# A change to a kernel

A Trainium2 kernel in Tile. Each change is traced through the code before it is run; then its result is given, and at the end why.

## The inputs

From the reference program:

~~~python
D_MODEL = 1024
BATCH = 1
SEQ = 256
DEPTH = 2
CHUNK = 64
N_META = 16
CONV_WIDTH = 31
POOL_WINDOWS = (2, 4, 8, 16)
N_POOL_GROUPS = len(POOL_WINDOWS)
POOL_GROUP = D_MODEL // N_POOL_GROUPS
D_FF = 2816
N_EXPERTS = 8
TOP_K = 2
D_FF_EXPERT = 3584
N_MIX_A = (DEPTH + 1) // 2
N_MIX_B = DEPTH // 2
N_DENSE = (DEPTH + 1) // 2
N_MOE = DEPTH // 2
RMS_EPS = 1e-6
LN_EPS = 1e-5
kernel_name = "hybrid_conv_pool_moe_encoder"
_drawn_inputs = setup_inputs
def setup_inputs(seed: int = 0) -> dict:
    key = jax.random.key(seed)
    ks = iter(jax.random.split(key, 32))
    D = D_MODEL
    def nrm(shape, fan_in):
        return jax.random.normal(next(ks), shape, jnp.float32) * (fan_in ** -0.5)
    def gain(shape):
        return 1.0 + 0.05 * jax.random.normal(next(ks), shape, jnp.float32)
    def bias(shape):
        return 0.02 * jax.random.normal(next(ks), shape, jnp.float32)
    return {
        "x": jax.random.normal(next(ks), (BATCH, SEQ, D), jnp.float32),
        "meta_tokens": jax.random.normal(next(ks), (N_META, D), jnp.float32),
        "conv_w_pw1": nrm((N_MIX_A, D, 2 * D), D),
        "conv_b_pw1": bias((N_MIX_A, 2 * D)),
        "conv_w_dw": nrm((N_MIX_A, CONV_WIDTH, D), CONV_WIDTH),
        "conv_b_dw": bias((N_MIX_A, D)),
        "conv_ln_g": gain((N_MIX_A, D)),
        "conv_ln_b": bias((N_MIX_A, D)),
        "conv_w_pw2": nrm((N_MIX_A, D, D), D),
        "conv_b_pw2": bias((N_MIX_A, D)),
        "pool_w_group": nrm((N_MIX_B, N_POOL_GROUPS, POOL_GROUP, POOL_GROUP), POOL_GROUP),
        "pool_scale": gain((N_MIX_B, D)),
        "ffn_w_gate": nrm((N_DENSE, D, D_FF), D),
        "ffn_w_up": nrm((N_DENSE, D, D_FF), D),
        "ffn_w_down": nrm((N_DENSE, D_FF, D), D_FF),
        "moe_w_router": nrm((N_MOE, D, N_EXPERTS), D),
        "moe_w_gate": nrm((N_MOE, N_EXPERTS, D, D_FF_EXPERT), D),
        "moe_w_up": nrm((N_MOE, N_EXPERTS, D, D_FF_EXPERT), D),
        "moe_w_down": nrm((N_MOE, N_EXPERTS, D_FF_EXPERT, D), D_FF_EXPERT),
        "mix_norm_g": gain((DEPTH, D)),
        "ffn_norm_g": gain((DEPTH, D)),
        "final_norm_g": gain((D,)),
    }
def setup_inputs(seed=0):
    import zlib
    import numpy as np
    out = dict(_drawn_inputs(seed))
    spreads = {}
    factors = {'conv_ln_b': 3.159}
    for name, (base, spread) in spreads.items():
        noise = np.random.default_rng([zlib.crc32(name.encode()), seed]).standard_normal(out[name].shape)
        drawn = base * np.exp(spread * noise) if base else spread * noise
        out[name] = __import__('jax').numpy.asarray(drawn.astype(out[name].dtype))
    for name, factor in factors.items():
        out[name] = (out[name] * factor).astype(out[name].dtype)
    return out
~~~

## The kernel

This version passes the check below. Parts that the changes do not touch are left out, as marked.

~~~python
import numpy as np
import concourse.bass as bass
import concourse.tile as tile
from concourse import mybir
F32 = mybir.dt.float32
F32R = mybir.dt.float32r
BF16 = mybir.dt.bfloat16
I32 = mybir.dt.int32
U32 = mybir.dt.uint32
AF = mybir.ActivationFunctionType
OP = mybir.AluOpType
PSUM = bass.MemoryType.PSUM
D = 1024
SEQ = 256
META = 16
T = SEQ + META
KC = D // 128
# ... lines 18 to 21 left out
NE = 8
# ... lines 23 to 26 left out
LN_EPS = 1e-5
RAW, RAW_BUFS, MORE_RAW = 2048, 10, (3, 2)
UNIT, W_BUFS = 1024, 4
FIRST_AHEAD, NORM_AFTER, INTERLEAVED = 3, 3, 4
WARM = [18, 18, 16, 14, 20, 48, 106]
PE_TAPS = ((4, 14), (5, TAPS), (6, TAPS), (7, TAPS))
# ... lines 33 to 39 stand in the diff
POOL_AFTER = (2, 4, 6, 7)
COLS = {}
_o = 0
for _n, _w in (("b_pw1", 16), ("w_dw", KC * TAPS), ("b_dw", KC), ("ln_g", KC), ("ln_b", KC),
               ("b_pw2", KC), ("mix_g0", KC), ("mix_g1", KC), ("ffn_g0", KC), ("ffn_g1", KC),
               ("pool_scale", KC), ("w_router", KC * NE)):
    COLS[_n] = slice(_o, _o + _w)
    _o += _w
NSMALL = _o
class Weights:
    def __init__(self, nc, raw_pool, hi_pool, lo_pool, tiles):
        self.nc, self.raw_pool, self.hi_pool, self.lo_pool = nc, raw_pool, hi_pool, lo_pool
        self.tiles, self.units = tiles, []
        for i, (_, sizes, *plain) in enumerate(tiles):
            s = 0
            for j, n in enumerate(sizes):
                self.units.append((i, s, n, j in (plain[0] if plain else ())))
# ... lines 57 to 63 stand in the diff
            self.held = pool
            return
        src, sizes, *_ = self.tiles[self.loaded]
        src = src() if callable(src) else src
        pool = pool or self.raw_pool
        t = pool.tile([128, RAW], F32, name="raw")
        s = 0
        if self.loaded == len(self.tiles) - 1:
            parts = [(n, None) for n in sizes]
        for n, behind in parts or [(sum(sizes), None)]:
            self.nc.sync.dma_start(t[:, s:s + n], src[:, s:s + n])
            if behind:
                behind()
            s += n
        self.raw[self.loaded], self.home[self.loaded] = t, pool
        self.loaded += 1
    def hi(self, upto=None):
        end = len(self.units) if upto is None else min(upto, len(self.units))
        while self.n_hi < end:
            i, s, n, plain = self.units[self.n_hi]
            if not plain and self.room >= self.ahead:
                break
            self.room += not plain
            if plain:
                self.done[self.n_hi] = (self.raw[i][:, s:s + n],)
            else:
                hi = self.hi_pool.tile([128, UNIT], F32R, name="w_hi")
                lo = self.lo_pool.tile([128, UNIT], F32R, name="w_lo")
                self.nc.scalar.copy(hi[:, :n], self.raw[i][:, s:s + n])
                self.done[self.n_hi] = (hi[:, :n], lo[:, :n])
            self.n_hi += 1
    def first(self, n_units, width):
        for j in range(n_units):
# ... lines 97 to 100 left out
            for c in range(0, n, width):
                yield self.raw[i][:, s + c:s + c + width], hi[:, c:c + width], lo[:, c:c + width]
        self.n_hi = self.n_lo = self.room = n_units
        del self.raw[0]
        self.load(self.home[0])
    def lo(self):
        while self.n_lo < self.n_hi:
            i, s, n, plain = self.units[self.n_lo]
            if not plain:
                hi, lo = self.done[self.n_lo]
                self.nc.vector.tensor_sub(lo, self.raw[i][:, s:s + n], hi.bitcast(F32))
            self.n_lo += 1
            if not plain:
                self.read(i)
    def read(self, i):
# ... lines 116 to 122 stand in the diff
            self.load(p)
    def scratch(self):
        return self.held.tile([128, RAW], F32, name="raw")
    def next(self):
        self.used += 1
        assert self.used <= self.n_lo
        return self.done.pop(self.used - 1)
    def release(self, n=1):
        for _ in range(n):
            i, *_, plain = self.units[self.freed]
            self.freed += 1
            if plain:
                self.read(i)
            else:
                self.room -= 1
        self.hi()
def body(tc, xT, w_pw1, w_pw2, w_gu, w_dn, w_pool, m_gate, m_up, m_down, small, moe_g,
# ... lines 140 to 143 left out
    PE, ACT, DVE, POOL = nc.tensor, nc.scalar, nc.vector, nc.gpsimd
    ctx = ExitStack()
    def pool(stack, name, bufs=1, **kw):
        return stack.enter_context(tc.tile_pool(name=name, bufs=bufs, reuse_waits="tile", **kw))
    ctx.enter_context(tc.manual_schedule())
    consts = pool(ctx, "consts")
    raw_pool = pool(ctx, "raw", RAW_BUFS)
    hi_pool = pool(ctx, "whi", W_BUFS)
    lo_pool = pool(ctx, "wlo", W_BUFS)
# ... lines 153 to 166 left out
    tiles = []
# ... lines 168 to 183 left out
    expert_at = {}
# ... lines 185 to 197 left out
    W = Weights(nc, raw_pool, hi_pool, lo_pool, tiles)
    load_x(0)
    W.load(parts=[(256, lambda k=k: load_x(k)) for k in (2, 4, 6)] +
           [(256, None), (512, None), (512, None)])
    W.load(parts=[(1024, None)] * 2)
# ... lines 203 to 205 left out
    POOL.iota(diff, pattern=[[1, SEQ]], base=0, channel_multiplier=-1,
              allow_small_or_imprecise_dtypes=True)
    diff_m = dconsts.tile([META, META], F32)
    POOL.iota(diff_m, pattern=[[1, META]], base=META, channel_multiplier=-1,
              allow_small_or_imprecise_dtypes=True)
    slots = consts.tile([128, 128], F32)
    POOL.iota(slots, pattern=[[1, 128]], base=1, channel_multiplier=0,
              allow_small_or_imprecise_dtypes=True)
# ... lines 214 to 226 left out
    ident = iw[0][:, :128]
# ... lines 228 to 233 left out
    twice = consts.tile([128, SMALL_CAP], F32)
# ... lines 235 to 237 left out
    g1 = consts.tile([128, KC], F32)
    def table(func):
        ACT.activation(spare, eps[:, 0:1], func)
    def rsqrt(dst, ms, e, scratch, n, p=128, beside=None):
        ev = RMS_EPS if e == 0 else LN_EPS
        s = scratch.tile([p, n], F32, name="rs_s", bufs=1)
        ACT.activation(s, ms, AF.Sqrt, bias=eps[:p, e:e + 1])
        if beside:
            beside()
        r0 = scratch.tile([p, n], F32, name="rs_r", bufs=1)
        DVE.reciprocal(r0, s)
        t1 = scratch.tile([p, n], F32, name="rs_t", bufs=1)
        DVE.scalar_tensor_tensor(t1, r0, -0.5, r0, op0=OP.mult, op1=OP.mult)
        DVE.scalar_tensor_tensor(t1, ms, ev, t1, op0=OP.add, op1=OP.mult)
        DVE.scalar_tensor_tensor(dst, t1, 1.5, r0, op0=OP.add, op1=OP.mult)
# ... lines 253 to 256 left out
        PE.matmul(ps, lhsT=w[0], rhs=x[0], start=first, stop=False)
        PE.matmul(ps, lhsT=w[0], rhs=x[1], start=False, stop=False)
        PE.matmul(ps, lhsT=w[1], rhs=x[0], start=False, stop=last)
# ... lines 260 to 274 left out
        ps = psum.tile([128, T], F32, name="mm")
# ... lines 276 to 283 left out
    def square(src, **kw):
        sq = tmp.tile([128, T], F32, name="sq", bufs=3)
# ... lines 286 to 293 left out
        PE.matmul(ps, lhsT=mean, rhs=x, start=(n == 0), stop=(n == KC - 1))
    with ExitStack() as cs:
# ... lines 296 to 305 left out
        for (raw, hi, lo), k in zip(W.first(2, 256), range(0, 2 * KC, 2)):
# ... lines 307 to 363 left out
        waiting, n_glu = [], [0]
        def evacuate(ps):
            waiting.append(ps)
# ... lines 367 to 387 left out
        W.ahead = FIRST_AHEAD
# ... lines 389 to 414 left out
        while diags:
# ... lines 416 to 436 left out
            if ABOUT in done and not cm:
                cm.append(pstat.tile([128, T], F32, name="cm"))
# ... lines 439 to 480 left out
        ws = [blocks(W.next(), KC) for _ in range(4)]
# ... lines 482 to 518 left out
    with ExitStack() as cs:
# ... lines 520 to 549 left out
        def pool_products(g, between=None):
            wh, wl = blocks(W.next(), 2)
            ps = [ppool.tile([128, 256], F32, name="pt") for _ in range(2)]
            ps.append(ppool.tile([META, 256], F32, name="pm", bufs=1))
# ... lines 554 to 563 left out
        for s in range(2):
# ... lines 565 to 571 left out
            for m in range(KC):
# ... lines 573 to 585 left out
                if s == 1:
                    g = col("mix_g1", m)
                    if last:
                        sq = square(h[:, m])
# ... lines 590 to 605 left out
        scratch = psum.tile([128, T], F32, name="mm")[:, :128]
# ... lines 607 to 610 left out
        yh, yl = (t.rearrange("p k t -> p (k t)")[:, :2 * D].rearrange("p (b d) -> p b d", b=2)
                  for t in (xh, xl))
        def weigh(g, src):
            d = slice(g * 256, g * 256 + 256)
            for b in range(2):
                r, hi, lo = rst[:, b:b + 1], yh[:, b, d], yl[:, b, d]
                ACT.activation(hi, src[b], AF.Copy, scale=r)
                DVE.scalar_tensor_tensor(lo, src[b], r, hi.bitcast(F32), op0=OP.mult,
                                         op1=OP.subtract)
# ... lines 620 to 629 left out
    xth = res.tile([128, 2, D], F32R, name="xth", bufs=1)
    xtl = res.tile([128, 2, D], F32R, name="xtl", bufs=1)
    rc = res.tile([128, 2, NE], F32, name="rc")
    posm = res.tile([128, 2, NE], F32, name="posm")
    posq = res.tile([128, 2, NE], F32, name="posq")
    rcq = res.tile([128, 2, NE, 3], F32, name="rcq")
    facts = res.tile([128, NE, 3], F32, name="facts")
    at = res.tile([128, NE], I32, name="at")
# ... lines 638 to 641 left out
    ids_i = res.tile([128, NE - 1], I32, name="ids_i")
    cnt_i = res.tile([128, 1], I32, name="cnt_i")
    rt = pool(ctx, "rt")
    with ExitStack() as cs:
# ... lines 646 to 689 left out
        def token_squares(i):
            src = feature_part(i)[0]
            to = src if i < 2 else feature_part(1)[0]
# ... lines 693 to 733 left out
        for t in range(2):
            ps = pp[:, t * NE:t * NE + NE]
            PE.matmul(ps, lhsT=upto, rhs=sel[:, t], start=True, stop=(t == 0))
            if t:
                PE.matmul(ps, lhsT=ones, rhs=sel[:, 0], start=False, stop=True)
        DVE.tensor_mul(posm, pp[:, :2 * NE].rearrange("p (t e) -> p t e", t=2), sel)
        token_squares(1)
        pc = tr[0][:, 0, 512 - NE:]
        for t in range(2):
            PE.matmul(pc, lhsT=ones, rhs=sel[:, t], start=(t == 0), stop=(t == 1))
# ... lines 744 to 749 left out
    def factors_of_tokens(beside):
# ... lines 751 to 753 left out
        DVE.tensor_scalar(mst, mst, 1.0 / D, None, op0=OP.mult)
        rsqrt(rst, mst, 0, rt, 2, beside=beside)
# ... lines 756 to 758 left out
        DVE.tensor_mul(dl, dl, rst)
        ACT.activation(ex, dl, AF.Exp)
    n_rest = NE - 1
    X = mybir.AxisListType.X
    def squares_of(scratch, i, n):
        t = scratch[:, 64 + 64 * i:64 + 64 * i + n * n_rest ** 2]
# ... lines 765 to 771 stand in the diff
        DVE.tensor_tensor(cmp, key[:, None, 1:].to_broadcast(shape),
                          key[:, 1:, None].to_broadcast(shape), op=OP.is_ge)
        DVE.reduce_sum(place, cmp, axis=X)
        DVE.memset(place_of[:, 0:1], 0.0)
        DVE.tensor_copy(place_of[:, 1:], place)
        DVE.tensor_tensor(hot, place[:, None, :].to_broadcast(shape),
                          slots[:, :n_rest, None].to_broadcast(shape), op=OP.is_equal)
# ... lines 779 to 784 stand in the diff
                          op0=OP.add)
        DVE.reduce_max(most, counts, axis=X)
        DVE.tensor_copy(cnt_i, most)
    def by_place(dst, src, scratch):
        shape = [128, 2, n_rest, n_rest]
        hot, t = squares_of(scratch, 0, 1), squares_of(scratch, 1, 2)
        DVE.tensor_tensor(t, src[:, :, None, 1:].to_broadcast(shape), hot.to_broadcast(shape),
                          op=OP.mult)
        DVE.reduce_sum(dst[:, :, 1:], t, axis=X)
        DVE.tensor_copy(dst[:, :, 0:1], src[:, :, 0:1])
    def of_tokens():
        for t in range(2):
            DVE.tensor_copy(rcq[:, t, :, 0], rst[:, t:t + 1].to_broadcast([128, NE]))
            DVE.tensor_copy(rcq[:, t, :, 1], token[:, t:t + 1].to_broadcast([128, NE]))
    wt = rt.tile([128, 2, 2], F32, name="wt")
    def weights_of_tokens(scratch):
        den = rt.tile([128, 2], F32, name="den")
        DVE.tensor_scalar(den, ex, 1.0, None, op0=OP.add)
        DVE.reciprocal(wt[:, :, 0], den)
        DVE.tensor_mul(wt[:, :, 1], wt[:, :, 0], ex)
        for t in range(2):
            DVE.tensor_scalar(rc[:, t], oh[:, t, 0], wt[:, t, 0:1], None, op0=OP.mult)
            DVE.scalar_tensor_tensor(rc[:, t], oh[:, t, 1], wt[:, t, 1:2], rc[:, t],
                                     op0=OP.mult, op1=OP.add)
        by_place(rcq[:, :, :, 2], rc, scratch)
    def rows_of_tokens(scratch):
        small, room = (scratch[:, i * NE:(i + 1) * NE] for i in range(2))
        has, row = (scratch[:, 32 + 16 * i:48 + 16 * i].rearrange("p (t e) -> p t e", t=2)
                    for i in range(2))
        t4, t4b = (scratch[:, 64 + 32 * i:96 + 32 * i].rearrange("p (t k e) -> p t k e", t=2, k=2)
                   for i in range(2))
        r4, m4 = (scratch[:, 128 + 4 * i:132 + 4 * i].rearrange("p (t k) -> p t k", t=2)
                  for i in range(2))
        s2, s4 = [128, 2, NE], [128, 2, 2, NE]
        DVE.tensor_scalar(small, place_of, float(BIG), None, op0=OP.is_ge)
        DVE.tensor_scalar(room, small, float(SMALL_CAP - CAP), float(CAP), op0=OP.mult, op1=OP.add)
        DVE.tensor_tensor(has, posm, room[:, None].to_broadcast(s2), op=OP.is_le)
        DVE.tensor_tensor(room, room, place_of, op=OP.mult)
        DVE.scalar_tensor_tensor(room, small, float(BIG * (CAP - SMALL_CAP) - CAP), room,
                                 op0=OP.mult, op1=OP.add)
        DVE.scalar_tensor_tensor(row, posm, -1.0, room[:, None].to_broadcast(s2),
                                 op0=OP.add, op1=OP.add)
        DVE.tensor_scalar(small, place_of, float(BIG - 1), None, op0=OP.not_equal)
        DVE.tensor_tensor(has, has, small[:, None].to_broadcast(s2), op=OP.mult)
        DVE.tensor_tensor(t4, oh, has[:, :, None].to_broadcast(s4), op=OP.mult)
        DVE.reduce_sum(m4, t4, axis=X)
        DVE.tensor_tensor(t4b, t4, row[:, :, None].to_broadcast(s4), op=OP.mult)
        DVE.reduce_sum(r4, t4b, axis=X)
        DVE.tensor_copy(rows_at, r4)
        DVE.tensor_mul(share, wt, m4)
    dense.close()
# ... lines 836 to 843 stand in the diff
            if width < 128:
                to = to.rearrange("p (a s) -> p a s", s=width)
                slot = slot[:, None].to_broadcast([128, 128 // width, width])
            if base:
                DVE.tensor_scalar(to, slot, float(base), own, op0=OP.add, op1=OP.is_equal)
            else:
                DVE.tensor_scalar(to, slot, own, None, op0=OP.is_equal)
    def gathered(ps, P, kk, width):
        for i in range(2):
            n = 0
            for x in (xth, xtl):
                for t in range(2):
                    PE.matmul(ps[:, i * width:(i + 1) * width],
# ... lines 857 to 862 stand in the diff
            PE.transpose(ps[:, i * n:(i + 1) * n], rows[:n, (kk + i) * 128:(kk + i + 1) * 128],
                         ident[:n, :n])
        src = ps[:, :2 * n].rearrange("p (i n) -> p i n", i=2)
        ACT.copy(x[:, :, :n], src)
        if not plain:
            DVE.tensor_sub(x[:, :, n:], src, x[:, :, :n].bitcast(F32))
    class Expert:
        def __init__(self, q, ws, pm):
            self.q, self.ws, self.pm, self.small = q, ws, pm, q >= BIG
            self.of, self.width = ("s", SMALL_CAP) if self.small else ("b", CAP)
            self.r, self.c = facts[:, q, 0:1], facts[:, q, 2:3]
            self.x = {}
        def tile(self, shape, dtype, name, bufs=1):
            return self.ws.tile(shape, dtype, name=name + self.of, bufs=bufs)
        def chunk(self, kk):
            n = self.width
            plain = kk == PLAIN_AT and not self.small
            self.x[kk] = self.tile(*(([128, 2, n], F32) if plain else ([128, 2, 2 * n], F32R)),
                                   "x%d" % kk)
            return self.x[kk], plain
        def assign(self, pos):
            self.P = self.ws.tile([128, 2, 128], F32R, name="P", bufs=2)
            assign(self.P, self.q, 0, self.width, pos)
        def features(self, kk, bank):
            x, plain = self.chunk(kk)
            n = self.width
            gathered(bank, self.P, kk, n)
            for i in range(2):
                g, src = g1[:, kk + i:kk + i + 1], bank[:, i * n:(i + 1) * n]
                ACT.activation(x[:, i, :n], src, AF.Copy, scale=g)
            if not plain:
                for i in range(2):
# ... lines 895 to 913 stand in the diff
        def factored_sums(self):
            self.sums = self.tile([128, SMALL_CAP], F32, "sums")
            DVE.tensor_scalar(self.sums, twice, self.r, None, op0=OP.mult)
        def back(self):
            ps = self.pm.tile([128, 512], F32, name="m")
            for t in range(2):
                PE.transpose(ps[:, t * 128:(t + 1) * 128], self.P[:, t].bitcast(F32), ident)
            last_PT.append(self.tile([128, 256], F32R, "PT"))
            ACT.copy(last_PT[0], ps[:, :256])
    last_PT, own_rows, fetched_rows = [], [], []
    dram = pool(ctx, "rows", space=bass.MemoryType.DRAM)
    x_rows = dram.tile([SEQ, D], F32, name="x_rows")
    y_rows = dram.tile([(BIG - 1) * CAP + (NE - BIG) * SMALL_CAP, D], F32, name="y_rows")
    def keep_rows(py, q, small):
        to, n = own_rows[q % 2], SMALL_CAP if small else CAP
        start = (BIG - 1) * CAP + (q - BIG) * n if small else q * n
        def keep(s):
            dst = to[:n, s * 512:(s + 1) * 512]
# ... lines 932 to 934 left out
        return [lambda: keep(0), lambda: keep(1), lambda: None,
                lambda: nc.scalar.dma_start(y_rows[start:start + n], to[:n])]
    def scatter(py, c, PT, pm, ws):
        y = {}
        def weigh(s, names=("yh", "yl")):
            yh, yl = y[s] = [ws.tile([128, 512], F32R, name=n, bufs=1) for n in names]
            ACT.activation(yh, py[s], AF.Copy, scale=c)
            DVE.scalar_tensor_tensor(yl, py[s], c, yh.bitcast(F32), op0=OP.mult,
                                     op1=OP.subtract)
        def rows(ps, s, ts=(0, 1)):
# ... lines 945 to 949 left out
    with ExitStack() as cs:
        ws = pool(cs, "mw", 2)
        pm = pool(cs, "mpm", 2, space=PSUM)
# ... lines 953 to 955 left out
        side = []
# ... lines 957 to 965 left out
        def project(ps, x, small, mid=None, behind=()):
# ... lines 967 to 999 left out
        def flip_small(gu, e):
            n = SMALL_CAP
            ps = pm.tile([128, 512], F32, name="m")
            for a, t in enumerate(gu):
                for j in range(4):
                    c = (a * 4 + j) * n
                    PE.matmul(ps[:, c:c + n], lhsT=t[:, j * 128:(j + 1) * 128], rhs=e.sums,
                              start=True, stop=True)
            v = ws.tile([128, 4 * n], F32, name="v", tag="ut", bufs=1)
            ACT.activation(v, ps[:, :4 * n], AF.Silu)
            DVE.tensor_mul(v, ps[:, 4 * n:], v)
            t = ws.tile([128, 4, 2 * n], F32R, name="hs", tag="hh", bufs=1)
            split(t[:, :, :n], t[:, :, n:], v.rearrange("p (j c) -> p j c", j=4))
            return t
        def down(py, hT, small, f, mid=None):
            for i in range(8):
                s, j = divmod(i, 4)
                if j % 2 == 0:
                    wh, wl = blocks(W.next(), 2)
                a, *b = [hT[:, j]] if small else flipped(hT, j)
                ps = py[s]
                first, last = f == 0 and j == 0, f == FT - 1 and j == 3
                PE.matmul(ps, lhsT=a, rhs=wh[:, j % 2], start=first, stop=False)
                if b:
                    PE.matmul(ps, lhsT=b[0], rhs=wh[:, j % 2], start=False, stop=False)
                PE.matmul(ps, lhsT=a, rhs=wl[:, j % 2], start=False, stop=last)
                if j % 2:
# ... lines 1027 to 1043 stand in the diff
            def products(ps, xs, src, first, last):
                t = w[:, n_w[0] % 2]
                n_w[0] += 1
                nc.sync.dma_start(t, src)
                for i, a in enumerate(xs):
                    PE.matmul(ps, lhsT=a, rhs=t, start=first and i == 0,
                              stop=last and i == len(xs) - 1)
# ... lines 1051 to 1072 stand in the diff
                        DVE.scalar_tensor_tensor(ht, pu, cr[:, 0:1], ht, op0=OP.mult, op1=OP.mult)
                        flip(ht, hT)
                        for s in range(2):
                            for j in range(4):
                                products(py[s], [t.bitcast(F32) for t in flipped(hT, j)],
                                         tile_of(m_down, q, f, s)[:, j * 512:(j + 1) * 512],
                                         f == 0 and j == 0, f == FT - 1 and j == 3)
                    ps = pm.tile([128, 512], F32, name="m")
                    for t in range(2):
                        PE.transpose(ps[:, t * 128:(t + 1) * 128], P[:, t].bitcast(F32), ident)
# ... lines 1083 to 1094 stand in the diff
        def all_features():
            token_lo(2)
            banks = [p.tile([128, 512], F32, name=n) for p, n in (
                (pm, "m"), (pm, "m"), (pg_pool, "pg"), (pu_pool, "pu"))]
            for kk, bank in zip((0, 6, 2, 4), banks):
                experts[0].features(kk, bank)
# ... lines 1101 to 1133 stand in the diff
            if last:
                W.ahead = LAST_AHEAD
# ... lines 1136 to 1150 stand in the diff
                        tile = res.tile([128, 2, D], F32, name="rows", tag=tag, bufs=1)
# ... lines 1152 to 1161 stand in the diff
                    kept[t, k] = (fetched_rows, own_rows)[k][t]
                    POOL.indirect_dma_start(
                        out=kept[t, k], out_offset=None, in_=y_rows[:, :],
                        in_offset=bass.IndirectOffsetOnAxis(ap=rows_at[:, t, k:k + 1], axis=0))
                def add_kept(t, k):
                    DVE.scalar_tensor_tensor(yacc[:, t], kept[t, k], share[:, t, k:k + 1],
                                             yacc[:, t], op0=OP.mult, op1=OP.add)
                assert not side
                for t in range(2):
                    for k in range(2):
# ... lines 1172 to 1181 stand in the diff
                new = experts[after_of[n_step]]
                behind = [lambda kk=kk, new=new: new.fetched(kk) for kk in range(0, KC, 2)]
            pg = pg_pool.tile([128, 512], F32, name="pg")
            hT = []
            def turn():
                if prev:
                    t, p = prev[0], prev[1]
                    hT.append(flip_small(t, p) if p.small else flip(t, flip_tiles()))
            project(pg, e.x, e.small, turn)
            W.release()
            if e.small:
                ht = [ws.tile([128, 512], F32, name=n, bufs=1) for n in ("ht", "ut")]
                ACT.copy(ht[0], pg)
                if f == 0:
                    e.factored_sums()
            else:
                ht = ws.tile([128, 512], F32, name="ht", bufs=1)
                ACT.activation(ht, pg, AF.Silu, scale=e.r)
            W.lo()
            pu = pu_pool.tile([128, 512], F32, name="pu")
            behind = project(pu, e.x, e.small, None, behind)
            W.release()
            if e.small:
                ACT.copy(ht[1], pu)
            else:
                DVE.scalar_tensor_tensor(ht, pu, e.r, ht, op0=OP.mult, op1=OP.mult)
            W.lo()
            for piece in behind:
                piece()
            if prev:
                _, p, pf = prev
                if pf == 0:
                    py_of[p.of] = sums(p.of)
                py = py_of[p.of]
                if last:
                    last_T = [[t[:, i] for i in range(2)] for t in [
                        ws.tile([128, 2, 256], F32R, name="last_T", tag="x%db" % k, bufs=1)
                        for k in (0, 2)]]
                down(py, hT[0], p.small, pf, (lambda: flip(ht, last_T)) if last else None)
                if pf == FT - 1:
                    side[:0] = keep_rows(py, p.q, p.small)
            prev = ht, e, f
        assert not side
        weigh, rows = scatter(py, experts[BIG - 1].c, last_PT[0], pm, ws)
        sq = ws.tile([128, 2, 2], F32, name="sq", bufs=1)
        r = ws.tile([128, 2], F32, name="r", bufs=1)
        junk = ws.tile([128, 512], F32, name="junk", tag="ht", bufs=1)
        cols = [slice(s * 512, s * 512 + 512) for s in range(2)]
        sums_of = {}
        def put(s):
            sums_of[s] = [p.tile([128, 512], F32, name=n)
                          for p, n in (((pg_pool, "pg"), (pu_pool, "pu")),
                                       ((py_pool, "pys0"), (py_pool, "pys1")))[s]]
            rows(sums_of[s], s)
        def add(s, t):
            y = yacc[:, t, cols[s]]
            DVE.tensor_add(y, sums_of[s][t], y)
# ... lines 1239 to 1247 stand in the diff
                    table(AF.Sqrt)
                wh, wl = blocks(W.next(), 2)
                x = [flipped(last_T, j + i) for i in range(2)]
                for i in range(2):
                    for p in range(2):
                        PE.matmul(py[s], lhsT=x[i][p], rhs=wh[:, i], start=False, stop=False)
                if s and j:
                    put(0)
                for i in range(2):
                    PE.matmul(py[s], lhsT=x[i][0], rhs=wl[:, i], start=False,
                              stop=j == 2 and i == 1)
                beside()
            if s:
                add(0, 0)
                add(0, 1)
# ... lines 1263 to 1285 stand in the diff
    chunks = lambda a: c(a.reshape(-1, 128).T)
    x = np.concatenate([i["meta_tokens"], i["x"][0]], axis=0)
    a = {}
    a["xT"] = c(x.reshape(T, KC, 128).transpose(2, 1, 0))
    w = i["conv_w_pw1"][0].reshape(KC, 128, 2, KC, 128)
# ... lines 1291 to 1293 left out
    w = np.stack([i["ffn_w_gate"][0], i["ffn_w_up"][0]], axis=1).reshape(KC, 128, 2, FC, 128)
# ... lines 1295 to 1312 left out
    a["small"] = c(np.concatenate([parts[n] for n in COLS], axis=1))
    a["moe_g"] = c(i["ffn_norm_g"][1])
# ... lines 1315 to 1328 left out
~~~

## The check

Each version is built for the chip and then run in the instruction-level simulator with its race detector on. The run must end, and the outputs must be finite and agree with the reference within bounds. A version can fail by a data race, a semaphore race, a deadlock, NaN or inf, wrong values, a read of memory that it has not written, or a refusal by the build. The simulator fills memory that was never written with NaN and refuses most reads of bytes that still belong to an earlier tile. Tile gives a tile its slot at its first write; tiles of one tag take their slots in the order in which the code first writes them, while other ready work may be reordered; a deadlock over slots is found when the kernel is built.

## Change 1, to the kernel above

~~~diff
--- before.py
+++ after.py
@@ -33,7 +33,7 @@
 DG, SOONER, SUMS_LAG = 8, 12, 2
 ABOUT = 5
 LINE = 16
-ALONE, SUMS_FROM, QUIET = 6, 3, 3
+ALONE, IDS_AT, COUNT_AT, SUMS_FROM, QUIET = 6, 1, 2, 4, 3
 PLAIN_AT = 6
 BIG, CAP, SMALL_CAP = 5, 128, 64
 LAST_AHEAD, LAST_FLIP, LAST_TABLE = 3, 3, (0, 2)
@@ -57,7 +57,7 @@
                 s += n
         self.left = [len(sizes) for _, sizes, *_ in tiles]
         self.raw, self.home, self.done, self.ahead = {}, {}, {}, W_BUFS
-        self.held, self.room = None, 0
+        self.held, self.once, self.room = None, None, 0
         self.loaded = self.n_hi = self.n_lo = self.used = self.freed = 0
     def load(self, pool=None, parts=None):
         if self.loaded == len(self.tiles):
@@ -116,7 +116,8 @@
         self.left[i] -= 1
         if not self.left[i]:
             del self.raw[i]
-            self.load(self.home[i])
+            if self.home[i] is not self.once:
+                self.load(self.home[i])
     def more(self, pool, stack, i):
         p = pool(stack, "more_raw%d" % i, MORE_RAW[i])
         for _ in range(MORE_RAW[i]):
@@ -765,7 +766,7 @@
         return t.rearrange("p (t q e) -> p t q e", t=n, q=n_rest)
     def places(scratch):
         hot, cmp = (squares_of(scratch, i, 1)[:, 0] for i in range(2))
-        key, place, most = scratch[:, :NE], scratch[:, NE:NE + n_rest], scratch[:, 2 * NE:2 * NE + 1]
+        key, place = scratch[:, :NE], scratch[:, NE:NE + n_rest]
         shape = [128, n_rest, n_rest]
         DVE.scalar_tensor_tensor(key, counts, float(NE), slots[:, :NE], op0=OP.mult,
                                  op1=OP.subtract)
@@ -779,6 +780,10 @@
         DVE.tensor_tensor(cmp, hot, slots[:, None, :n_rest].to_broadcast(shape), op=OP.mult)
         DVE.reduce_sum(place, cmp, axis=X)
         DVE.tensor_copy(ids_i, place)
+    def count_most(scratch):
+        hot, cmp = (squares_of(scratch, i, 1)[:, 0] for i in range(2))
+        most = scratch[:, 0:1]
+        shape = [128, n_rest, n_rest]
         DVE.tensor_tensor(cmp, hot, counts[:, None, 1:].to_broadcast(shape), op=OP.mult)
         DVE.reduce_sum(counts[:, 1:], cmp, axis=X)
         DVE.tensor_scalar(counts[:, BIG:], counts[:, BIG:], float(CAP - SMALL_CAP), None,
@@ -836,8 +841,8 @@
     hs.close()
     cds.close()
     W.more(pool, ctx, 1)
-    yacc = pool(ctx, "yacc").tile([128, 2, D], F32, name="yacc")
-    POOL.memset(yacc, 0.0)
+    W.once = pool(ctx, "once")
+    W.load(W.once)
     def assign(P, q, base, width, pos):
         for t in range(2):
             to, slot, own = P[:, t], slots[:, :width], pos[:, t, q:q + 1]
@@ -857,6 +862,10 @@
                               lhsT=x[:, t, (kk + i) * 128:(kk + i + 1) * 128],
                               rhs=P[:, t, :width], start=(n == 0), stop=(n == 3))
                     n += 1
+    def fetch_rows(rows, q, n):
+        POOL.indirect_dma_start(
+            out=rows[:n], out_offset=None, in_=x_rows[:, :],
+            in_offset=bass.IndirectOffsetOnAxis(ap=at[:n, q:q + 1], axis=0))
     def gathered_rows(x, rows, kk, n, pm, plain):
         ps = pm.tile([128, 512], F32, name="m")
         for i in range(2):
@@ -895,19 +904,17 @@
                     g, src = g1[:, kk + i:kk + i + 1], bank[:, i * n:(i + 1) * n]
                     DVE.scalar_tensor_tensor(x[:, i, n:], src, g, x[:, i, :n].bitcast(F32),
                                              op0=OP.mult, op1=OP.subtract)
-        def factors(self):
-            ps = self.pm.tile([128, 512], F32, name="m")
+        def factors(self, n=3):
+            self.f = self.pm.tile([128, 512], F32, name="m")
             for t in range(2):
-                PE.matmul(ps[:, :3], lhsT=self.P[:, t].bitcast(F32), rhs=rcq[:, t, self.q],
-                          start=(t == 0), stop=(t == 1))
-            DVE.tensor_copy(facts[:, self.q], ps[:, :3])
-            DVE.tensor_copy(at[:, self.q:self.q + 1], ps[:, 1:2])
+                PE.matmul(self.f[:, :n], lhsT=self.P[:, t].bitcast(F32),
+                          rhs=rcq[:, t, self.q, :n], start=(t == 0), stop=(t == 1))
+        def known(self, n=3):
+            DVE.tensor_copy(facts[:, self.q, :n], self.f[:, :n])
+            DVE.tensor_copy(at[:, self.q:self.q + 1], self.f[:, 1:2])
         def fetch(self, rows):
-            n = self.width
             self.rows = rows
-            POOL.indirect_dma_start(
-                out=rows[:n], out_offset=None, in_=x_rows[:, :],
-                in_offset=bass.IndirectOffsetOnAxis(ap=at[:n, self.q:self.q + 1], axis=0))
+            fetch_rows(rows, self.q, self.width)
         def fetched(self, kk):
             x, plain = self.chunk(kk)
             gathered_rows(x, self.rows, kk, self.width, self.pm, plain)
@@ -1027,17 +1034,15 @@
                     if i == LAST_FLIP and mid:
                         mid()
                     beside()
-        def second_groups():
-            count = nc.values_load(cnt_i[0:1, 0:1], min_val=0, max_val=SEQ + CAP - SMALL_CAP,
-                                   skip_runtime_bounds_check_because="a count of the SEQ tokens")
+        def second_groups(count):
             hT = flip_tiles()
-            x = {kk: ws.tile([128, 2, 128], F32, name="x", tag="x%ds" % kk, bufs=1)
-                 for kk in range(0, KC, 2)}
-            w = ws.tile([128, 2, 512], F32, name="w", tag="yh", bufs=1)
-            ht = ws.tile([128, 512], F32, name="ut", bufs=1)
+            tile = raw_pool.tile([128, RAW], F32, name="raw")
+            x = tile[:, :1024].rearrange("p (k s) -> p k s", k=KC)
+            w = tile[:, 1024:].rearrange("p (n c) -> p n c", n=2)
+            ht = ws.tile([128, 512], F32, name="ht", bufs=1)
             cr = ws.tile([128, LINE], F32, name="cr2", bufs=1)[:, :3]
-            PT = hT[0][0][:, :256]
             P = ws.tile([128, 2, 128], F32R, name="P", bufs=2)
+            PT = ws.tile([128, 256], F32R, name="PT", tag="PTb", bufs=1)
             pg, pu = [p.tile([128, 512], F32, name=n) for p, n in ((pg_pool, "pg"), (pu_pool, "pu"))]
             py = sums("s")
             n_w = [0]
@@ -1051,22 +1056,20 @@
             with tc.If(count > CAP, preferred_fallthrough_block=False):
                 for q in range(NE):
                     assign(P, q, CAP if q < BIG else SMALL_CAP, 128, posq)
-                    for kk in range(0, KC, 2):
-                        ps = pm.tile([128, 512], F32, name="m")
-                        gathered(ps, P, kk, 128)
-                        for i in range(2):
-                            ACT.activation(x[kk][:, i], ps[:, i * 128:(i + 1) * 128], AF.Copy,
-                                           scale=g1[:, kk + i:kk + i + 1])
                     ps = pm.tile([128, 512], F32, name="m")
                     for t in range(2):
                         PE.matmul(ps[:, :3], lhsT=P[:, t].bitcast(F32), rhs=rcq[:, t, q],
                                   start=(t == 0), stop=(t == 1))
                     DVE.tensor_copy(cr, ps[:, :3])
+                    DVE.tensor_copy(at[:, q:q + 1], ps[:, 1:2])
+                    fetch_rows(fetched_rows[0], q, 128)
+                    for kk in range(0, KC, 2):
+                        gathered_rows(x[:, kk:kk + 2], fetched_rows[0], kk, 128, pm, True)
                     for f in range(FT):
                         for src, ps in ((m_gate, pg), (m_up, pu)):
                             for k in range(KC):
                                 p, i = divmod(k, KC // 2)
-                                products(ps, [x[k - k % 2][:, k % 2]],
+                                products(ps, [x[:, k]],
                                          tile_of(src, q, f, p)[:, i * 512:(i + 1) * 512],
                                          k == 0, k == KC - 1)
                         ACT.activation(ht, pg, AF.Silu, scale=cr[:, 0:1])
@@ -1083,12 +1086,13 @@
                     ACT.copy(PT, ps[:, :256])
                     weigh, rows = scatter(py, cr[:, 2:3], PT, pm, ws)
                     for s in range(2):
-                        weigh(s, ("ht", "yl"))
+                        weigh(s)
                         for t in range(2):
                             ps = pm.tile([128, 512], F32, name="m")
                             rows([ps], s, [t])
                             y = yacc[:, t, s * 512:(s + 1) * 512]
                             DVE.tensor_add(y, ps, y)
+                norm_and_store()
         experts = {0: Expert(0, ws, pm)}
         experts[0].assign(posm)
         after_assign()
@@ -1101,33 +1105,33 @@
         factors_of_tokens(all_features)
         exponentials()
         scratch = ws.tile([128, 256], F32, name="scratch", tag="PTb", bufs=1)
-        places(scratch)
-        by_place(posq, posm, scratch)
-        for q in range(1, NE):
-            expert_at[q] = nc.values_load(
-                ids_i[0:1, q - 1:q], engines=(mybir.EngineType.SP,), min_val=1, max_val=NE - 1,
-                skip_runtime_bounds_check_because="each is one of experts 1 to 7")
         of_tokens()
-        weights_of_tokens(scratch)
-        second_groups()
         gain1 = [ws.tile([128, 256], F32, name="gain1", tag="x%ds" % kk, bufs=1)
                  for kk in range(0, KC, 2)]
         for i, t in enumerate(gain1):
-            nc.scalar.dma_start(t, bass.AP(tensor=moe_g.tensor, offset=moe_g.offset + i * 256,
+            nc.gpsimd.dma_start(t, bass.AP(tensor=moe_g.tensor, offset=moe_g.offset + i * 256,
                                            ap=[[0, 128], [1, 256]]))
         table(AF.Silu)
-        side += [experts[0].factors, lambda: rows_of_tokens(scratch),
-                 lambda: DVE.tensor_add(twice, ident[:, :64], ident[:, 64:128])]
+        side += [lambda: experts[0].factors(2),
+                 lambda: (experts[0].known(2), places(scratch)),
+                 lambda: (count_most(scratch), by_place(posq, posm, scratch)),
+                 lambda: (weights_of_tokens(scratch),
+                          DVE.tensor_add(twice, ident[:, :64], ident[:, 64:128]))]
+        before = lambda: None
         for q in range(1, NE):
             e = experts[q] = Expert(q, ws, pm)
-            side += [lambda e=e: e.assign(posq), e.factors]
+            side += [lambda e=e, before=before: (before(), e.assign(posq)), e.factors]
+            before = e.known
             if q == BIG - 1:
                 side.append(e.back)
+        side.append(before)
         after_of = {ALONE - 1: BIG}
         for n_step, (q, f) in enumerate(steps):
             if f == FT - 1 and q + 1 not in (BIG, NE):
                 after_of[n_step] = q + 1
         prev, py_of, n_fetched = None, {}, 0
+        def fetch(q):
+            experts[q].fetch(fetched_rows[n_fetched % 2])
         for n_step, (q, f) in enumerate(steps):
             e = experts[q]
             last = n_step == len(steps) - 1
@@ -1136,15 +1140,24 @@
                 gain = W.scratch()
                 nc.scalar.dma_start(gain[:, :D], bass.AP(
                     tensor=final_g.tensor, offset=final_g.offset, ap=[[0, 128], [1, D]]))
+            if n_step == IDS_AT:
+                for i in range(1, NE):
+                    expert_at[i] = nc.values_load(
+                        ids_i[0:1, i - 1:i], engines=(mybir.EngineType.SP,), min_val=1,
+                        max_val=NE - 1,
+                        skip_runtime_bounds_check_because="each is one of experts 1 to 7")
+            if n_step == COUNT_AT:
+                count = nc.values_load(cnt_i[0:1, 0:1], min_val=0,
+                                       max_val=SEQ + CAP - SMALL_CAP,
+                                       skip_runtime_bounds_check_because="a count of SEQ tokens")
             if n_step == SUMS_FROM:
+                yacc = W.once.tile([128, 2, D], F32, name="raw")
                 x_of = {}
-                def sums_begin(t):
+                def gains(t):
                     x_of[t] = ws.tile([128, D], F32, name="x_of", tag="yh", bufs=1)
-                    DVE.tensor_add(x_of[t], xth[:, t].bitcast(F32), xtl[:, t].bitcast(F32))
-                def gains(t):
                     for i, g in enumerate(gain1):
-                        x = x_of[t][:, i * 256:(i + 1) * 256]
-                        DVE.tensor_mul(x, x, g)
+                        c = slice(i * 256, (i + 1) * 256)
+                        DVE.tensor_mul(x_of[t][:, c], yacc[:, t, c], g)
                     nc.gpsimd.dma_start(x_rows[t * 128:(t + 1) * 128], x_of[t])
                 def freed():
                     for rows, tag in ((own_rows, "xth"), (fetched_rows, "xtl")):
@@ -1152,10 +1165,11 @@
                         rows += [tile[:, i] for i in range(2)]
                 pieces = []
                 for t in range(2):
-                    pieces += [lambda t=t: sums_begin(t),
-                               lambda t=t: DVE.tensor_add(yacc[:, t], x_of[t], yacc[:, t]),
+                    pieces += [lambda t=t: DVE.tensor_add(yacc[:, t], xth[:, t].bitcast(F32),
+                                                          xtl[:, t].bitcast(F32)),
                                lambda t=t: gains(t)]
-                side[:0] = pieces + [freed]
+                temp = ws.tile([128, 256], F32, name="scratch", tag="ut", bufs=1)
+                side[:0] = pieces + [freed, lambda: rows_of_tokens(temp)]
             if n_step == len(steps) - 1:
                 kept = {}
                 def bring(t, k):
@@ -1172,10 +1186,11 @@
                         bring(t, k)
                 side += [lambda: None] * 5
                 side += [lambda t=t, k=k: add_kept(t, k) for t in range(2) for k in range(2)]
-            if n_step + 1 in after_of:
-                new = after_of[n_step + 1]
-                assert n_step > SUMS_FROM
-                experts[new].fetch(fetched_rows[n_fetched % 2])
+            if n_step + 1 in after_of and n_step > SUMS_FROM:
+                fetch(after_of[n_step + 1])
+                n_fetched += 1
+            if n_step in after_of and n_step - 1 <= SUMS_FROM:
+                fetch(after_of[n_step])
                 n_fetched += 1
             behind = []
             if n_step in after_of:
@@ -1239,9 +1254,10 @@
         def squares(s, t):
             ACT.activation(junk, yacc[:, t, cols[s]], AF.Square, scale=D ** -0.5,
                            accum_out=sq[:, s, t:t + 1])
-        o = [ws.tile([128, 512], F32, name="o", tag=k, bufs=1) for k in ("x4b", "ut")]
+        o = [[ws.tile([128, 512], F32, name="o", tag=k, bufs=1), own_rows[t][:, :512]]
+             for t, k in enumerate(("x4b", "ut"))]
         def gained(t):
-            POOL.tensor_mul(o[t], yacc[:, t, cols[0]], gain[:, :512])
+            POOL.tensor_mul(o[t][0], yacc[:, t, cols[0]], gain[:, :512])
         for s in range(2):
             for j in range(0, 4, 2):
                 if (s, j) == LAST_TABLE:
@@ -1263,23 +1279,26 @@
             weigh(s, (("yh", "yl"), ("hh", "hl"))[s])
         warm(pm.tile([128, 512], F32, name="m")[:, :128], WARM[4])
         put(1)
-        for t in range(2):
-            gained(t)
-            squares(0, t)
-        for t in range(2):
-            add(1, t)
-            squares(1, t)
-        DVE.tensor_add(sq[:, 0], sq[:, 0], sq[:, 1])
-        rsqrt(r, sq[:, 0], 0, ws, 2)
-        for t in range(2):
-            for s in range(2):
-                y, f = yacc[:, t, cols[s]], r[:, t:t + 1]
-                if s == 0:
-                    y = o[t]
-                    ACT.activation(y, y, AF.Copy, scale=f)
-                else:
-                    DVE.scalar_tensor_tensor(y, y, f, gain[:, 512:D], op0=OP.mult, op1=OP.mult)
-                (nc.scalar, nc.sync)[s].dma_start(out[t * 128:(t + 1) * 128, cols[s]], y)
+        def norm_and_store(add=lambda s, t: None):
+            for t in range(2):
+                gained(t)
+                squares(0, t)
+            for t in range(2):
+                add(1, t)
+                squares(1, t)
+            DVE.tensor_add(sq[:, 0], sq[:, 0], sq[:, 1])
+            rsqrt(r, sq[:, 0], 0, ws, 2)
+            for t in range(2):
+                for s in range(2):
+                    y, f = o[t][s], r[:, t:t + 1]
+                    if s == 0:
+                        ACT.activation(y, y, AF.Copy, scale=f)
+                    else:
+                        DVE.scalar_tensor_tensor(y, yacc[:, t, cols[1]], f, gain[:, 512:D],
+                                                 op0=OP.mult, op1=OP.mult)
+                    (nc.scalar, nc.sync)[s].dma_start(out[t * 128:(t + 1) * 128, cols[s]], y)
+        norm_and_store(add)
+        second_groups(count)
     ctx.close()
 def layout(i):
     c = np.ascontiguousarray
~~~

### Trace

1. The diff in order.
 - Constants: `IDS_AT` 1, `COUNT_AT` 2, `SUMS_FROM` 3→4.
 - `Weights`: `once`; a tile homed there triggers no reload.
 - `places` is split. `count_most` takes the count part; `most` moves to scratch column 0.
 - `yacc` and its memset give way to pool `once`, one raw tile.
 - `fetch_rows` is factored out. `factors` splits into `factors(n)` and `known(n)`, with a PSUM "m" tile held between them.
 - `second_groups(count)`: x and w come from a `raw_pool` tile, `ht` is tagged "ht", `PT` is tagged "PTb", rows are fetched from `x_rows`, and `norm_and_store()` runs inside the `If`.
 - The side list is re-ordered, `gain1` loads move to gpsimd, and the register loads move to steps 1 and 2.
 - `yacc` becomes a tile of `once`; `rows_of_tokens` uses `temp` (tag "ut").
 - Fetch timing changes. `o` gets a half in `own_rows`. The tail becomes `norm_and_store`, called once outside and once inside the `If`, with `second_groups` last.

2. Scratch. Do `hot` and `place` survive from `places` to `count_most`? `hot` covers columns 64 to 112 and `cmp` 128 to 176. Between the two calls nothing writes scratch. `most = scratch[:, 0:1]` overlays `key`, which only `places` reads. `by_place` then uses `hot` and t at 128 to 225, inside 256. `counts` is overwritten only in `count_most`, after `key` was formed. The order inside `lambda: (count_most(scratch), by_place(posq, posm, scratch))` closes it.

3. Are `facts`, `ids_i` and `cnt_i` written before they are read? `known(2)` and `places` are side piece 2, and `count_most` is piece 3. Step 0 reads `e.r` after the first `project`, ids are loaded at step 1 and the count at step 2. The body of `project` is left out, so the number of pieces it pops is not visible. A product of 8 blocks from units of 1024 takes 4 units; `down` pops one piece per unit, and the same rate in `project` would cover all of this. No fault is shown.

4. Does expert 0 miss `facts[:, 0, 2]`? `factors(2)` writes only columns 0 and 1. Column 2 is `self.c`, and the printed use is `scatter(py, experts[BIG - 1].c, ...)`, expert 4, which gets n=3. The other experts are weighted through `share`. `rcq[..., 2]` is filled in piece 4, before expert 1's `factors` in piece 6.

5. The "m" tile `self.f` is held from one piece to a later one. Slots are 2, so `flip` in between uses the other one and frees it. Fetched pieces start at step 5, while the list has 4+14+1+1 = 20 pieces, so it should be drained well before that at about ten pops a step.

6. `yacc` in `once`. The raw tile there is about the 16th ahead (10+3+2+1), and a step consumes 6, so by step 4 some 24 have been read. The first write, `DVE.tensor_add(yacc[:, t], xth..., xtl...)`, replaces memset plus add, and no earlier contribution to `yacc` remains because `second_groups` moved to the end. The missing reload matches `self.home[i] is not self.once`.

7. Ids on SP. Tiles of expert 1 or 5 start after steps 0 to 5, at MoE tile 36 or later. At step 1 about 22 are loaded, so `expert_at` is set first.

8. Fetches. At n_step 4 the first condition needs `n_step > 4` and is false. At 5 the second holds, since 5-1 <= 4, so `fetch(5)` runs. If step 6 is also in `after_of`, expert 1 is fetched at step 5 into the other buffer. At 6 the second condition fails, so nothing is fetched twice. `freed` is piece 5 of step 4, so the row lists exist.

9. `temp` has tag "ut". Its accesses all lie in one piece of step 4, before the first small expert at step 7 uses "ut". The gains read `gain1` ("x0s" and on) before expert 5's chunks take those slots.

10. Tail, first call. `norm_and_store(add)` writes `o[t][0]` (tags "x4b", "ut"), `own_rows[t][:, :512]`, `junk`, `sq` and `r`. `own_rows` held `kept[t, 1]`, already added into `yacc`. Tracked accesses order these.

11. Second call, inside the `If`. The same tiles are written again: `gained(t)` writes `o[t][0]`, and `squares` runs `ACT.activation(junk, yacc[:, t, cols[s]], AF.Square, ...)`. All of them therefore stay live across the whole of `second_groups`. Does any tile of `second_groups` want one of their slots?
 - `o`: "x4b" and "ut". `second_groups` no longer uses "ut".
 - `PT`: "PTb". `last_PT` was last read by `rows` in `put(1)`, before the first norm, so it is released.
 - `weigh(s)`: "yh" and "yl", whose earlier tiles are consumed by then.
 - x and w: one of ten `raw_pool` slots, free once the weights are read. `gain` holds only its own slot.
 - `ht = ws.tile([128, 512], F32, name="ht", bufs=1)` against `junk = ws.tile([128, 512], F32, name="junk", tag="ht", bufs=1)`. These have the same pool `ws`, the same tag "ht" and one slot.

12. The "ht" case by hand. The tile takes its slot at its first write. `junk` gets the single "ht" slot at `squares(0, 0)` of the first call. Its last access is `squares(1, 1)` of the second call, the statement after the expert loop in the `If`. In between, `ACT.activation(ht, pg, AF.Silu, scale=cr[:, 0:1])` is the first write of the new `ht`, at q=0, f=0. It needs the slot, so it waits for `junk` to be released. The release depends on every access of `junk`, and the later accesses come after `ht` in ACT's own program order.

13. Can the cycle open? A second slot would open it, but both say `bufs=1`. A fresh `junk` per call would too, but it is created once, before `put`, and `squares` closes over it. Nor does the `If` help: it is placed as a unit, and both the write of `ht` and the second use of `junk` lie inside it, in this order. Before the change `ht` here was tagged "ut", `second_groups` ran ahead of the steps, and `junk` had no use after it. Whether the count at run time exceeds `CAP` does not matter, because slots are assigned when the kernel is built.

14. Ranking. The wait of `ht` on `junk` is certain on every schedule and is met at the build, ahead of any simulated read or value. The pops hidden in `project` are only a small open point. The forecast is a deadlock over the "ht" slot, found when the kernel is built.

Verdict before the run: it deadlocks (chance of passing: 8 in 100).

### Result

The version deadlocked.

~~~text
DeadlockException: Deadlock detected!
Tile ht_12289 (needed by I-12356, InstActivation from kernel.py::1075) is waiting for a slot of tag 'ht' (without tag= or offset=, a tile's tag is its name) of pool 'mw' (bufs=1); all of that tag's slots are held by junk_12186.
If the tiles on a line above must be live at the same time, raise bufs= for their tag or give some of them another tag.
  line 1344, in kernel: with tile.TileContext(nc) as tc:
~~~

## Trying a fix

Steps 11 to 13 found it: at kernel.py::1075, Silu first writes ht_12289 while junk_12186 holds the only "ht" slot of pool mw, kept by the `squares` inside the `If`. The new `ht` needs another slot; "x0b" has equal size, and its `last_T` is read out.

~~~diff
--- before.py
+++ after.py
@@ -1040,5 +1040,5 @@
             x = tile[:, :1024].rearrange("p (k s) -> p k s", k=KC)
             w = tile[:, 1024:].rearrange("p (n c) -> p n c", n=2)
-            ht = ws.tile([128, 512], F32, name="ht", bufs=1)
+            ht = ws.tile([128, 512], F32, name="ht", tag="x0b", bufs=1)
             cr = ws.tile([128, LINE], F32, name="cr2", bufs=1)[:, :3]
             P = ws.tile([128, 2, 128], F32R, name="P", bufs=2)
~~~

`ht` takes 2048 bytes per partition, as do the [128, 2, 256] tiles already under "x0b", so no space is added. `last_T` is last read by the tail's products, ahead of `second_groups`, so its release needs nothing from the `If`. `junk` keeps "ht" for both norms. The remaining risk is a second slot or register fault behind this one, perhaps in `flip_tiles` or `project`, whose bodies are left out. Chance of passing: 77 in 100.

The patched version passed the check.

The run confirms that moving `ht` to "x0b" removes the cycle and that the risks guessed at in `flip_tiles` and `project` did not show; the patched version was not run on a chip. The patch cures the fault for the check. It gives up no part of the change and leaves `junk` alone in "ht" for both norms. Step 13's fresh `junk` per call is another place to mend.

## Why change 1 failed

The deciding rule is Tile's stated behaviour: a tile takes its slot at its first write, and the slot is free only after all its accesses. A closed-over tile used by two calls therefore stays live between them. Before the change, `ht` in `second_groups` was tagged "ut" and stood ahead of the expert steps, while `junk` was created later and used by one tail only.

On a chip. The build stops while the instructions are being ordered, so no program exists and nothing reaches a chip.

The trace in hindsight. The forecast was right. Steps 12 and 13 decided it.

Step 7's "at MoE tile 36 or later" leaves out that `down` runs one step late: 6×4 + 5×2 = 34 tiles make up steps 0 to 5. Its conclusion stands. Step 6's "some 24" likewise omits that lag: 16 + 6 = 22 are consumed before step 4, and conversion ahead may add some. Step 13's remark that before the change `junk` had no use after `second_groups` is also false: every use of `junk` came after it, and none before it, so no cycle could form.

Steps 3, 5, 7 and 9 rest on the left-out parts of `project` or the left-out `steps` list. The failing build did not settle all of those doubts. The patched version leaves those lines as they were and passed, so no fault showed there.

To carry over. When a tail is turned into a function called twice, list the tiles it closes over: each that both calls use stays live between them and holds one slot of its tag. Where the second call must come after the code between the calls, as here in ACT's own program order, that code must manage with the tag's remaining slots; with `bufs=1` none remains, so it may not first write another tile of that tag.
